# A change to a kernel

A Trainium2 kernel in raw Bass. Each change is traced through the code before it is run; then its result is given, and at the end why.

## The inputs

From the reference program:

~~~python
D_MODEL = 1024
BATCH = 1
SEQ = 512
DEPTH = 1
DEC_BATCH = 8
DEC_SEQ = 16
PAST_LEN = 256
CHUNK = 64
N_META = 16
META_CHUNK = -1
Q_BLOCK = 128
D_CONV = D_MODEL
CONV_W = 3
N_HEADS = 8
D_QK = 64
D_V = 2 * D_QK
D_ATTN = N_HEADS * D_V
PROJ_SIZES = (D_CONV, D_CONV, D_CONV, N_HEADS * 2 * D_QK, N_HEADS * 2 * D_QK, D_ATTN, D_MODEL, D_MODEL)
PROJ_SPLITS = (D_CONV, 2 * D_CONV, 3 * D_CONV, 3 * D_CONV + N_HEADS * 2 * D_QK, 3 * D_CONV + N_HEADS * 4 * D_QK, 3 * D_CONV + N_HEADS * 4 * D_QK + D_ATTN, 3 * D_CONV + N_HEADS * 4 * D_QK + D_ATTN + D_MODEL)
D_PROJ = 3 * D_CONV + N_HEADS * 4 * D_QK + D_ATTN + 2 * D_MODEL
N_GROUPS = 4
EXP_PER_GROUP = 8
N_EXPERTS = N_GROUPS * EXP_PER_GROUP
TOP_K_INNER = 2
D_EXPERT = D_MODEL // 4
ALPHA = (2.0 * DEPTH) ** 0.25
BETA = (8.0 * DEPTH) ** -0.25
LN_EPS = 1e-5
RMS_EPS = 1e-5
kernel_name = 'hybrid_conv_diffattn_hmoe_stream_step'
_drawn_inputs = setup_inputs
def setup_inputs(seed: int = 0) -> dict:
    key = jax.random.key(seed)
    ks = jax.random.split(key, 24)
    nrm = jax.random.normal
    f32 = jnp.float32
    return {
        'x_prompt': nrm(ks[0], (BATCH, SEQ, D_MODEL), f32),
        'x_sample': nrm(ks[1], (DEC_BATCH, DEC_SEQ, D_MODEL), f32),
        'cache_k': nrm(ks[2], (DEPTH, DEC_BATCH, N_META + PAST_LEN, N_HEADS, 2 * D_QK), f32),
        'cache_v': nrm(ks[3], (DEPTH, DEC_BATCH, N_META + PAST_LEN, N_HEADS, D_V), f32),
        'state_conv': nrm(ks[4], (DEPTH, DEC_BATCH, CONV_W - 1, D_CONV), f32),
        'meta_tokens': nrm(ks[5], (N_META, D_MODEL), f32),
        'w_in': nrm(ks[6], (DEPTH, D_MODEL, D_PROJ), f32) * D_MODEL ** -0.5,
        'conv_w': nrm(ks[7], (DEPTH, CONV_W, D_CONV), f32) * CONV_W ** -0.5,
        'lambda_qk': nrm(ks[8], (DEPTH, 4, D_QK), f32) * 0.1,
        'subln_g': 1.0 + 0.02 * nrm(ks[9], (DEPTH, D_V), f32),
        'w_branch': nrm(ks[10], (DEPTH, 2, D_CONV, D_MODEL), f32) * D_CONV ** -0.5,
        'w_out': nrm(ks[11], (DEPTH, D_MODEL, D_MODEL), f32) * (D_MODEL ** -0.5 * BETA),
        'ln1_g': 1.0 + 0.02 * nrm(ks[12], (DEPTH, D_MODEL), f32),
        'ln1_b': 0.02 * nrm(ks[13], (DEPTH, D_MODEL), f32),
        'w_group': nrm(ks[14], (DEPTH, D_MODEL, N_GROUPS), f32) * D_MODEL ** -0.5,
        'b_group': 0.01 * nrm(ks[15], (DEPTH, N_GROUPS), f32),
        'w_router': nrm(ks[16], (DEPTH, D_MODEL, N_EXPERTS), f32) * D_MODEL ** -0.5,
        'b_router': 0.01 * nrm(ks[17], (DEPTH, N_EXPERTS), f32),
        'w_gate_up': nrm(ks[18], (DEPTH, N_EXPERTS, D_MODEL, 2 * D_EXPERT), f32) * D_MODEL ** -0.5,
        'w_down': nrm(ks[19], (DEPTH, N_EXPERTS, D_EXPERT, D_MODEL), f32) * (D_EXPERT ** -0.5 * BETA),
        'ln2_g': 1.0 + 0.02 * nrm(ks[20], (DEPTH, D_MODEL), f32),
        'ln2_b': 0.02 * nrm(ks[21], (DEPTH, D_MODEL), f32),
    }
def setup_inputs(seed=0):
    import zlib
    import numpy as np
    out = dict(_drawn_inputs(seed))
    spreads = {}
    factors = {'subln_g': 6.148, 'b_group': 174.034, 'b_router': 8.0, 'ln2_g': 25.573, 'ln2_b': 23.831}
    for name, (base, spread) in spreads.items():
        noise = np.random.default_rng([zlib.crc32(name.encode()), seed]).standard_normal(out[name].shape)
        drawn = base * np.exp(spread * noise) if base else spread * noise
        out[name] = jnp.asarray(drawn.astype(out[name].dtype))
    for name, factor in factors.items():
        out[name] = (out[name] * factor).astype(out[name].dtype)
    return out
~~~

## The kernel

This version passes the check below. Parts that the changes do not touch are left out, as marked.

~~~python
from contextlib import ExitStack
import concourse.bass as bass
import numpy as np
from concourse import mybir
F32 = mybir.dt.float32
F32R = mybir.dt.float32r
U32 = mybir.dt.uint32
I32 = mybir.dt.int32
ALU = mybir.AluOpType
ACT = mybir.ActivationFunctionType
AX = mybir.AxisListType
P = 128
D = 1024
KT = D // P
META, SEQ, STREAMS, NEW, PAST = 16, 512, 8, 16, 256
SAMPLE = STREAMS * NEW
T = META + SEQ + SAMPLE
TOK = SEQ + SAMPLE
HALF = T // 2
TB = TOK // P
# ... lines 21 to 26 left out
ALPHA = 2.0 ** 0.25
EPS = 1e-5
SCALE = 64 ** -0.5
MASKED = -1e30
EXPERTS, PER_GROUP, GROUPS = 32, 8, 4
DE = 256
SPARE = (2 * TOK) // (P + 1)
BLOCKS = EXPERTS + SPARE
ROUND = 1.5 * 2 ** 23
NONE = 1 << 15
COL = {"h": 0, "bg": D, "cg": 2 * D, "q": 3 * D, "k": 4 * D, "v": 5 * D, "gc": 6 * D, "ga": 7 * D}
UNITS = ["h", "cg", "bg", "gc", "ga", "k", "v", "q"]
NU = len(UNITS)
C_ID, C_SPREAD, C_MASK, C_UPPER = 0, 128, 384, 640
C_GROUP, C_EXPERT, C_BLOCK, C_FIRST, C_SIGN, C_TOKEN, C_COLUMN = 768, 800, 832, 848, 880, 881, 892
# ... lines 42 to 64 left out
def slab(nc, ctx, name, floats):
    base = (nc.sbuf_base + 31) // 32 * 32
    ctx.enter_context(nc.sbuf_tensor(name, [P, floats], F32))
    return lambda name, shape, dt, at: nc.alloc_sbuf_tensor_at(name, shape, dt, offset=base + 4 * at)
def project_and_attend(nc, d, keep):
    with ExitStack() as ctx:
        sb = lambda name, shape, dt=F32: ctx.enter_context(nc.sbuf_tensor(name, shape, dt))
        pb = lambda name, shape: ctx.enter_context(nc.psum_tensor(name, shape, F32))
        sem = lambda name: ctx.enter_context(nc.semaphore(name))
        yc, ya, const = keep["yc"], keep["ya"], keep["const"]
# ... lines 75 to 114 left out
        ident = const[:, C_ID:C_ID + P]
# ... lines 116 to 129 left out
        exp_done = [s["exp_done0"], s["exp_done1"]]
# ... lines 131 to 152 left out
        def columns(u, half):
            first, w = (0, HALF) if UNITS[u] in ("h", "cg", "k", "v") else (META, TOK // 2)
# ... lines 155 to 217 left out
        def _(pe):
# ... lines 219 to 251 left out
            def unit(i, u, attend):
                n = NU * i + u
                pe.wait_ge(s["split_lo"], n + 1)
                first = u == 0 and not attend
# ... lines 256 to 303 left out
            def turn_cache(i, f):
                if f % 2 == 0:
                    bank, full, free, n = bank_t, "t_full", "t_free", fill_t(i, f // 2)
                else:
                    bank, full, free, n = bank_o, "o_full", "o_free", fill_o(i, f // 2) + 1
# ... lines 309 to 437 left out
        def _(act):
# ... lines 439 to 519 left out
            def take_rows(i, n):
                if n == 0:
                    wait(act, s["kv_stored"], 96 * i)
                rows = (k_rows, v_rows)[n]
# ... lines 524 to 530 left out
                which = "kv"[n]
# ... lines 532 to 633 left out
        def _(v):
# ... lines 635 to 775 left out
            def split_head(k):
                v.wait_ge(s["ya_hi_done"], k + 1)
                v.tensor_tensor(ya_lo[:, k], ya[:, k], ya_hi[:, k].bitcast(F32), ALU.subtract).then_inc(s["ya_lo_done"], 1)
            def evict_branch(br, m, par):
                n = BRANCH[br] + m
                v.wait_ge(s["gate_ready"], KT * br + m + 1)
                for half in range(2):
# ... lines 783 to 785 left out
                    v.tensor_tensor(to, bank_u[half][:, 0:TOK // 2], gate[:, par, cols], ALU.mult).then_inc(evicted[half], 1)
            def norm_and_evict(i):
                n = BRANCH[0] + NU - 1
                v.wait_ge(s["o_free"], fill_o(i, O_NORM) + 2)
                for half in range(2):
# ... lines 791 to 794 left out
                    v.tensor_tensor(one(yc, NU - 1, cols), bank_u[half][:, 0:TOK // 2], gate[:, (NU - 1) % 2, cols], ALU.mult).then_inc(evicted[half], 1)
# ... lines 796 to 853 left out
            def second_branch(q, par, end):
# ... lines 855 to 859 left out
                if end:
                    v.wait_ge(s["gate_ready"], 2 * KT)
                    for half in range(2):
                        cols = slice(TOK // 2 * half, TOK // 2 * (half + 1))
                        v.wait_ge(s["half_done"], 2 * (BRANCH[1] + m) + half + 1)
                        v.tensor_tensor(gated[:, cols], bank_u[half][:, 0:TOK // 2], gate[:, par, cols], ALU.mult).then_inc(evicted[half], 1)
                        v.drain()
                        v.tensor_tensor(one(yc, m, cols), gated[:, cols], one(yc, m, cols), ALU.add).then_inc(s["merged_done"], 1)
# ... lines 868 to 872 left out
                v.tensor_tensor(one(yc, m), gated, one(yc, m), ALU.add).then_inc(s["merged_done"], 1)
                v.wait_ge(s["merged_hi"], m + 1)
                v.tensor_tensor(one(x_lo, m), one(yc, m), one(x_hi, m).bitcast(F32), ALU.subtract)
            turns(v, body, second_branch)
def route(nc, d, keep):
    with ExitStack() as ctx:
# ... lines 879 to 884 stand in the diff
        w_raw = [keep["w_out_raw"][:, k, :] for k in range(2)]
        w_raw += keep["w_out_late"] + [up[:, 2 * k:2 * k + 2, :].rearrange("p a n -> p (a n)") for k in range(3)]
        w_hi, w_lo = (keep[n][:].rearrange("p (k n) -> p k n", n=D) for n in ("w_hi_space", "w_lo_space"))
        x_rows = sb("rx_rows", [P, 2, D])
        free = keep["ya"][:].rearrange("p k t -> p (k t)")
        pre, hT = free[:, 0:2 * D].rearrange("p (b n) -> p b n", n=D), free[:, 2 * D:3 * D].rearrange("p (k c) -> p k c", k=KT)
        ln_g, ln_b = free[:, 3 * D:4 * D], free[:, 4 * D:5 * D]
        w_router, b_router = sb("w_router_sb", [P, KT, 36]), sb("b_router_sb", [P, 36])
        stats, mv, scratch, eps = sb("stats", [P, 12]), sb("mv", [P, 2]), sb("scratch1", [P, 4]), sb("eps1", [P, 1])
        logits = sb("logits", [P, EXPERTS])
        group8, top8, idx8 = sb("group8", [P, 8]), sb("top8", [P, 8]), sb("idx8", [P, 8], U32)
        group_f, picks = sb("group_f", [P, 1]), sb("picks", [P, TB, 2])
        masked, both = sb("masked", [P, EXPERTS]), sb("both", [P, TB, EXPERTS])
# ... lines 898 to 908 stand in the diff
        bank_table = bank[1][0]
        tile_logits = lambda b: bank_l[:, 64 * b:64 * b + 36] if b < TB - 1 else bank_h[0][:, 0:36]
        w_loaded, rows_in = keep["w_out_in"], keep["rows_in"]
        x_loaded, h_stored = ([sem(f"{n}{x}") for x in range(2)] for n in ("x_loaded", "h_stored"))
        small_in, split_hi, split_lo, out_done, taken = (sem(n) for n in ("small_in", "split_hi", "split_lo", "out_done", "taken"))
        var_ready, root_done, h_ready, h_turned, h_taken, logits_done, logits_taken = (sem(n) for n in (
# ... lines 915 to 921 stand in the diff
                sp.dma_start(w_raw[k], d["w_out"][0, P * k:P * (k + 1), :]).then_inc(w_loaded[k], 16)
            for k in range(2, 4):
                sp.dma_start(x_rows[:, k - 2], d["x_prompt"][0, P * (k - 2):P * (k - 1), :]).then_inc(x_loaded[k - 2], 16)
            sp.dma_start(column[:], d["const"][:, C_COLUMN:C_END]).then_inc(small_in, 16)
            sp.dma_start(ln_g, d["ln1_g"].to_broadcast((P, D))).then_inc(small_in, 16)
            sp.dma_start(ln_b, d["ln1_b"].to_broadcast((P, D))).then_inc(small_in, 16)
# ... lines 928 to 936 left out
            for b in range(2, TB):
                src = d["x_prompt"][0, P * b:P * (b + 1), :] if b < QB else d["x_sample"].rearrange("s q d -> (s q) d")
                sp.wait_ge(taken, b - 1)
# ... lines 940 to 942 left out
                sp.dma_start(d["h_rows"][P * b:P * (b + 1), :], h[:, b, :]).then_inc(h_stored[b % 2], 16)
# ... lines 944 to 949 stand in the diff
            def out_rows(b):
                wait(pe, taken, b - 1)
                for k in range(KT):
                    if k == 6 and b > 0:
                        turn_h(b - 1)
                    rows = slice(P * b, P * (b + 1))
# ... lines 956 to 982 left out
            def prefix(b):
                pe.wait_ge(both_ready, b + 1)
                pe.matmul(bank_c[:, EXPERTS * b:EXPERTS * (b + 1)], const[:, C_UPPER:C_UPPER + P], both[:, b, :],
                          start=(b == 0), stop=True, skip_group_check=True)
                out = bank_c[:, EXPERTS * (b + 1):EXPERTS * (TB + 1)].rearrange("p (t e) -> p t e", e=EXPERTS)
                pe.matmul(out, ones[:], both[:, b:b + 1, :].to_broadcast((P, TB - b, EXPERTS)),
                          start=False, stop=True, skip_group_check=True).then_inc(prefixed, 1)
            def table(b):
                pe.wait_ge(placed, 2 * (b + 1))
# ... lines 992 to 1001 stand in the diff
            for b in range(TB):
                out_rows(b)
# ... lines 1004 to 1009 left out
            pe.wait_ge(taken, TB - 1)
# ... lines 1011 to 1015 left out
            keep_busy(5)
            prefix(TB - 2)
            table(2)
            keep_busy(6)
            prefix(TB - 1)
# ... lines 1021 to 1027 stand in the diff
                act.wait_ge(w_loaded[k], 16)
                act.copy(w_hi[:, k], w_raw[k]).then_inc(split_hi, 1)
            up_raw, down_raw, (up_hi, _), (down_hi, _) = keep["up_raw"][0], keep["down_raw"][0], keep["up_parts"], keep["down_parts"]
            def split_up(x):
                act.copy(up_hi[:, 2 * x:2 * x + 2, :], up_raw[:, 2 * x:2 * x + 2, :]).then_inc(keep["up_hi_done"], 1)
            act.wait_ge(consts_done, 1)
            for b in range(TB):
# ... lines 1035 to 1039 left out
                act.wait_ge(var_ready, b + 1)
                act.activation(scratch[:, 0:1], mv[:, 1:2], ACT.Sqrt, bias=eps[:, 0:1], scale=1.0).then_inc(root_done, 1)
                for half in range(2):
                    act.wait_ge(h_turned, 2 * b + half + 1)
                    wait(act, logits_done, b)
                    act.copy(hT[:, 4 * half:4 * half + 4, :], bank_h[half][:].rearrange("p (k c) -> p k c", k=4)).then_inc(h_taken, 1)
# ... lines 1046 to 1048 left out
            for x in range(2):
                act.copy(down_hi[:, 0, x, :], down_raw[:, x, :]).then_inc(keep["down_hi_done"], 1)
# ... lines 1051 to 1069 stand in the diff
            g.wait_ge(out_done, TB)
            g.memset(keep["rows"][:], 0.0)
# ... lines 1072 to 1074 left out
            g.wait_ge(token_ready, 1)
            for j in range(2):
                g.indirect_dma_start(out=keep["rows"][:, j, :], out_offset=None, in_=d["h_rows"],
                                     in_offset=bass.IndirectOffsetOnAxis(ap=token[:, j:j + 1], axis=0),
                                     bounds_check=TOK - 1, oob_is_err=False).then_inc(rows_in[j], 16)
        def vector(v):
            for k in range(KT):
                v.wait_ge(split_hi, k + 1)
                v.tensor_tensor(w_lo[:, k], w_raw[k], w_hi[:, k].bitcast(F32), ALU.subtract).then_inc(split_lo, 1)
# ... lines 1084 to 1091 stand in the diff
            def norm(b):
                v.wait_ge(out_done, b + 1)
                v.wait_ge(x_loaded[b % 2], 16 * (b // 2 + 1))
                p = pre[:, b % 2, :]
                for strip, cols in enumerate(halves):
                    last = v.scalar_tensor_tensor(p[:, cols], x_rows[:, b % 2, cols], ALPHA, bank[b % 2][strip][:], ALU.mult, ALU.add)
                last.then_inc(taken, 1)
# ... lines 1099 to 1102 left out
                v.bn_aggr(mv[:], stats[:]).then_inc(var_ready, 1)
# ... lines 1104 to 1106 left out
                v.wait_ge(root_done, b + 1)
                v.reciprocal(scratch[:, 1:2], scratch[:, 0:1])
                v.drain()
                for cols in halves:
                    v.scalar_tensor_tensor(h[:, b, cols], p[:, cols], scratch[:, 1:2], ln_b[:, cols], ALU.mult, ALU.add).then_inc(h_ready, 1)
            def pick(b):
                v.wait_ge(logits_done, b + 1)
                v.tensor_tensor(group8[:, 0:GROUPS], tile_logits(b)[:, 0:GROUPS], b_router[:, 0:GROUPS], ALU.add)
                v.tensor_tensor(logits[:], tile_logits(b)[:, GROUPS:GROUPS + EXPERTS], b_router[:, GROUPS:GROUPS + EXPERTS], ALU.add).then_inc(logits_taken, 1)
# ... lines 1116 to 1130 left out
                v.tensor_tensor(shifted[:, b, 4:5], top8[:, 1:2], top8[:, 0:1], ALU.subtract).then_inc(shifted_ready, 1)
                v.drain()
                v.tensor_copy(picks[:, b, :], idx8[:, 0:2]).then_inc(picked, 1)
# ... lines 1134 to 1137 left out
                v.tensor_tensor(both[:, b, :], hot[:, 0, b, :], hot[:, 1, b, :], ALU.add).then_inc(both_ready, 1)
            def select(b0, b1):
# ... lines 1140 to 1146 left out
                for b in range(b0, b1):
                    for x in range(2):
                        v.tensor_scalar(place[:, b, x, :], column[:], rank[:, x, b:b + 1], None, ALU.is_equal).then_inc(placed, 1)
# ... lines 1150 to 1153 left out
                    select(b - 2, b - 1)
                pick(b - 1)
# ... lines 1156 to 1179 stand in the diff
                            const[0:1, C_FIRST + 1:C_FIRST + TB].rearrange("p (a x) -> p a x", a=1).to_broadcast((1, EXPERTS, TB - 1)), ALU.is_gt)
            v.drain()
            v.tensor_reduce(spare_f[:], above_count[:], AX.XY, ALU.add)
            v.drain()
            v.tensor_copy(eid[:, SPARE:SPARE + 1], spare_f[:]).then_inc(keep["spare_counted"], 1)
            (up_hi, up_lo) = keep["up_parts"]
            for x in range(3):
# ... lines 1187 to 1192 stand in the diff
        sb = lambda name, shape, dt=F32: ctx.enter_context(nc.sbuf_tensor(name, shape, dt))
        sem = lambda name: keep["sem"]("e_" + name)
        const, eid = keep["const"], keep["eid"]
        ident = const[:, C_ID:C_ID + P]
        up_raw, down_raw, (up_hi, up_lo), (down_hi, down_lo) = keep["up_raw"], keep["down_raw"], keep["up_parts"], keep["down_parts"]
        rows, y_rows = keep["rows"], keep["y_rows"]
# ... lines 1199 to 1205 stand in the diff
        rows_in, y_stored = keep["rows_in"], two("y_stored")
        up_in, down_in, up_hi_done, up_lo_done, down_hi_done, down_lo_done = (
            keep[n] for n in ("up_in", "down_in", "up_hi_done", "up_lo_done", "down_hi_done", "down_lo_done"))
        (up_used, down_used, x_turned, x_hi_done, x_lo_done,
         silu_done, act_done, a_turned, a_hi_done, a_lo_done, y_taken) = (sem(n) for n in (
             "up_used", "down_used", "x_turned",
             "x_hi_done", "x_lo_done", "silu_done", "act_done", "a_turned", "a_hi_done", "a_lo_done", "y_taken"))
        spare_laid, spare_table, spare_ready = (sem(n) for n in ("spare_laid", "spare_table", "spare_ready"))
# ... lines 1214 to 1224 left out
        hot, over, column = keep["hot"], keep["over"], keep["column"]
        free = y_rows[:].rearrange("p a n -> p (a n)")
        cut = lambda at, n: free[:, at:at + n]
        place = cut(0, 2 * TB * P).rearrange("p (n b c) -> p n b c", n=2, c=P)
        of_spare = cut(1280, 4 * TB * SPARE).rearrange("p (n b x) -> p n b x", n=2, b=TB)
        extra, ends, starts, zeros = (cut(1460 + EXPERTS * x, EXPERTS) for x in range(4))
        rank, first, lap, row, none = (cut(1588 + 10 * x, 10).rearrange("p (n b) -> p n b", n=2) for x in range(5))
        ids = cut(1638, 2 * TB).rearrange("p (n b) -> p n b", n=2)
        empty = cut(1648, 2 * SPARE)
# ... lines 1234 to 1237 left out
        def all_blocks(eng, stretch, lay_out_spare):
            eng.wait_ge(keep["spare_counted"], 1)
# ... lines 1240 to 1244 left out
        def sync(sp):
# ... lines 1246 to 1260 left out
            def stretch(j0, j1):
                keep["spare"] = j0 > 0
                run(sp, body, j0, j1)
                sp.wait_ge(y_stored[0], 16 * ((j1 + 1) // 2))
                sp.wait_ge(y_stored[1], 16 * (j1 // 2))
            all_blocks(sp, stretch, lambda: sp.wait_ge(spare_ready, 1))
        def gpsimd(g):
            def gather(j):
                wait(g, x_turned, 2 * (j - 1))
                g.indirect_dma_start(out=rows[:, j % 2, :], out_offset=None, in_=d["h_rows"],
                                     in_offset=bass.IndirectOffsetOnAxis(ap=token[:, j:j + 1], axis=0),
# ... lines 1272 to 1280 stand in the diff
                for j in range(j0, j1):
                    if j + 3 < j1:
# ... lines 1283 to 1286 left out
                g.wait_ge(y_stored[0], 16 * ((j1 + 1) // 2))
                g.wait_ge(y_stored[1], 16 * (j1 // 2))
            all_blocks(g, stretch, lambda: g.wait_ge(spare_ready, 1))
        def tensor(pe):
            def turn_rows(j, n, par):
                pe.wait_ge(rows_in[par], 16 * (n + 1))
# ... lines 1293 to 1309 left out
            def turn_act(j):
                pe.wait_ge(act_done, j + 1)
                wait(pe, a_lo_done, j)
                for k in range(2):
                    last = pe.transpose(bank_a[:, P * k:P * (k + 1)], act_rows[:, P * k:P * (k + 1)], ident)
                last.then_inc(a_turned, 1)
# ... lines 1316 to 1321 stand in the diff
                        cols = slice(512 * strip, 512 * (strip + 1))
                        pe.matmul(bank_d[:, cols], aT_hi[:, k, :], down_hi[:, par, k, cols], start=(k == 0), stop=False)
                        pe.matmul(bank_d[:, cols], aT_hi[:, k, :], down_lo[:, par, k, cols], start=False, stop=False)
                        last = pe.matmul(bank_d[:, cols], aT_lo[:, k, :], down_hi[:, par, k, cols], start=False, stop=(k == 1))
# ... lines 1326 to 1333 left out
            def stretch(j0, j1):
# ... lines 1335 to 1338 left out
                if j0 == 0:
                    keep["keep_busy"](4)
                if j0 == 0:
                    for j in range(j1):
                        body(j, j // 2, j % 2, j == 0, j1 - 1 - j)
                else:
# ... lines 1345 to 1353 stand in the diff
                    for n in range(2):
                        last = pe.matmul(bank_x[0][:, 0:2 * SPARE], place[:, n, b, :], of_spare[:, n, b, :],
# ... lines 1356 to 1358 left out
        def scalar(act):
            def split_up(j, n, par, parts=range(4)):
                act.wait_ge(up_in[par], 16 * (n + 1))
                for x in parts:
                    wait(act, up_used, 4 * j - 3 + x)
                    act.copy(up_hi[:, 2 * x:2 * x + 2, :], up_raw[par][:, 2 * x:2 * x + 2, :]).then_inc(up_hi_done, 1)
            def split_down(j, n, par):
                act.wait_ge(down_in[par], 16 * (n + 1))
                for x in range(2):
                    wait(act, down_used, 2 * j - 3 + x)
                    act.copy(down_hi[:, par, x, :], down_raw[par][:, x, :]).then_inc(down_hi_done, 1)
            def take_rows(j, par):
                for half in range(2):
                    act.wait_ge(x_turned, 2 * j + half + 1)
                    act.copy(xT_hi[:, par, 4 * half:4 * half + 4, :], bank_x[half][:].rearrange("p (k c) -> p k c", k=4)).then_inc(x_hi_done, 1)
# ... lines 1374 to 1380 stand in the diff
                if left > 0:
                    split_up(j + 1, n + 1 if par else n, 1 - par, range(3))
# ... lines 1383 to 1392 left out
                act.copy(aT_hi[:], bank_a[:, 0:2 * P].rearrange("p (k c) -> p k c", k=2)).then_inc(a_hi_done, 1)
# ... lines 1394 to 1401 left out
        def vector(v):
            def split_up(j, par, parts=range(4)):
                for x in parts:
                    v.wait_ge(up_hi_done, 4 * j + x + 1)
                    s = slice(2 * x, 2 * x + 2)
                    v.tensor_tensor(up_lo[:, s, :], up_raw[par][:, s, :], up_hi[:, s, :].bitcast(F32), ALU.subtract).then_inc(up_lo_done, 1)
            def take_rows(j, par):
                for half in range(2):
                    v.wait_ge(x_hi_done, 2 * j + half + 1)
                    s = slice(4 * half, 4 * half + 4)
                    v.tensor_tensor(xT_lo[:, par, s, :], bank_x[half][:].rearrange("p (k c) -> p k c", k=4), xT_hi[:, par, s, :].bitcast(F32),
                                    ALU.subtract).then_inc(x_lo_done, 1)
            def body(j, n, par, first, left):
                for x in range(2):
                    v.wait_ge(down_hi_done, 2 * j + x + 1)
                    v.tensor_tensor(down_lo[:, par, x, :], down_raw[par][:, x, :], down_hi[:, par, x, :].bitcast(F32), ALU.subtract).then_inc(down_lo_done, 1)
# ... lines 1418 to 1427 left out
                v.tensor_tensor(aT_lo[:], bank_a[:, 0:2 * P].rearrange("p (k c) -> p k c", k=2), aT_hi[:].bitcast(F32), ALU.subtract).then_inc(a_lo_done, 1)
# ... lines 1429 to 1436 left out
            def lay_out_spare():
                for par in range(2):
                    v.wait_ge(y_stored[par], 16 * (EXPERTS // 2))
# ... lines 1440 to 1462 left out
                v.scalar_tensor_tensor(row, lap, -float(P), rank, ALU.mult, ALU.add)
                v.scalar_tensor_tensor(first, lap, -1.0, first, ALU.add, ALU.add)
                v.drain()
                v.tensor_tensor(row, row, none, ALU.add)
                v.drain()
# ... lines 1468 to 1476 stand in the diff
                                const[0:1, C_BLOCK:C_BLOCK + SPARE].rearrange("p (j a) -> p j a", a=1).to_broadcast((1, SPARE, EXPERTS)), ALU.is_le)
                v.drain()
                v.tensor_reduce(eid_f[0:1], compare[0:1], AX.X, ALU.add)
                v.drain()
                v.tensor_scalar(eid_f[0:1], eid_f[0:1], float(EXPERTS - 1), None, ALU.min)
                v.drain()
                v.tensor_copy(eid[:, 0:SPARE], eid_f[0:1])
                v.wait_ge(spare_table, 1)
# ... lines 1485 to 1491 stand in the diff
        return {"sync": sync, "tensor": tensor, "scalar": scalar, "gpsimd": gpsimd, "vector": vector}
def combine(nc, d, keep):
# ... lines 1494 to 1564 stand in the diff
                if b < LAST:
                    v.sem_inc(scaled, 1)
                else:
                    for cols in halves:
                        v.scalar_tensor_tensor(y[:, cols], y[:, cols], scratch[:, b, 1:2], ln_b[:, cols], ALU.mult, ALU.add).then_inc(last_ready, 1)
# ... lines 1570 to 1574 left out
def program(nc, d):
    with ExitStack() as ctx:
        sb = lambda name, shape, dt=F32: ctx.enter_context(nc.sbuf_tensor(name, shape, dt))
        x_place = slab(nc, ctx, "x_slab", 2 * KT * T)
# ... lines 1579 to 1589 stand in the diff
            keep[name] = [sem(f"{name}{x}") for x in range(count)]
        for name in ("up_hi_done", "up_lo_done", "down_hi_done", "down_lo_done"):
            keep[name] = sem(name)
# ... lines 1593 to 1602 stand in the diff
        banks = ctx.enter_context(nc.psum_tensor("banks", [P, 8 * 512], F32))
        keep["ps"] = lambda x, n=1: banks[:, 512 * x:512 * (x + n)]
        keep["rows_in"] = [sem("rows_in0"), sem("rows_in1")]
        with nc.sbuf_tensor("hot", [P, 2, TB, EXPERTS], F32) as hot, nc.sbuf_tensor("over", [P, TB + 1, EXPERTS], F32) as over, \
                nc.sbuf_tensor("column", [P, P], F32) as column, \
                nc.sbuf_tensor("first_up", [P, KT, 512], F32) as up, nc.sbuf_tensor("first_down", [P, 2, D], F32) as down, \
                nc.sbuf_tensor("w_hi_space", [P, KT * D], F32R) as w_hi, nc.sbuf_tensor("w_lo_space", [P, KT * D], F32R) as w_lo:
# ... lines 1610 to 1658 left out
~~~

## The check

Each version is built for the chip and then run in the instruction-level simulator with its race detector on. The run must end, and the outputs must be finite and agree with the reference within bounds. A version can fail by a data race, a semaphore race, a deadlock, NaN or inf, wrong values, a read of memory that it has not written, or a refusal by the build. The simulator fills memory that was never written with NaN and refuses most reads of bytes that still belong to an earlier tile.

## Change 1, to the kernel above

~~~diff
--- before.py
+++ after.py
@@ -879,6 +879,7 @@
         sb = lambda name, shape, dt=F32: ctx.enter_context(nc.sbuf_tensor(name, shape, dt))
         sem = lambda name: keep["sem"]("r_" + name)
         m_hi, m_lo, const, h = keep["x_hi"], keep["x_lo"], keep["const"], keep["h"]
+        row_weight = keep["row_weight"]
         eid, hot, over, expd, weights, soft = keep["eid"], keep["hot"], keep["over"], keep["expd"], keep["weights"], keep["soft"]
         ident = const[:, C_ID:C_ID + P]
         up, down = keep["up_raw"][0], keep["down_raw"][0]
@@ -898,11 +899,11 @@
         shifted = sb("shifted", [P, TB, 8])
         ones = sb("ones1", [P, P])
         above_count, spare_f = sb("above_count", [1, EXPERTS, TB - 1]), sb("spare_f", [1, 1])
-        column, choice_id = keep["column"], sb("choice_id", [P, 2 * TB])
+        column, token_id = keep["column"], sb("token_id", [P, TB])
         work, rank = sb("work", [P, 2, 2, EXPERTS]), sb("rank", [P, 2, TB])
-        place, of_block = sb("place", [P, TB, 2, P]), sb("of_block", [P, TB, 2, 2 * EXPERTS])
-        empty = sb("empty", [P, 2 * EXPERTS])
-        choice, token = keep["choice"], keep["token"]
+        place, of_block, of_weight = sb("place", [P, TB, 2, P]), sb("of_block", [P, TB, 2, EXPERTS]), sb("of_weight", [P, TB, 2, EXPERTS])
+        empty = sb("empty", [P, EXPERTS])
+        token = keep["token"]
         ps = keep["ps"]
         bank = [[ps(0), ps(1)], [ps(6), ps(5)]]
         bank_h, bank_l, bank_c = [ps(2), ps(3)], ps(4), ps(7)
@@ -915,7 +916,8 @@
             "var_ready", "root_done", "h_ready", "h_turned", "h_taken", "logits_done", "logits_taken"))
         picked, shifted_ready, both_ready, prefixed, blocks_placed, placed, table_done, token_ready, consts_done = (sem(n) for n in (
             "picked", "shifted_ready", "both_ready", "prefixed", "blocks_placed", "placed", "table_done", "token_ready", "consts_done"))
-        exp_done, weights_ready = sem("exp_done"), sem("weights_ready")
+        exp_done, weights_ready, weights_laid, token_taken, weights_turned = (sem(n) for n in (
+            "exp_done", "weights_ready", "weights_laid", "token_taken", "weights_turned"))
         SMALL = 16 * 7
         def sync(sp):
             for k in range(5, KT):
@@ -944,6 +946,8 @@
             sp.wait_ge(h_ready, 2 * TB)
             sp.dma_start(d["h_rows"][P * (TB - 1):TOK, :], h[:, TB - 1, :]).then_inc(h_stored[(TB - 1) % 2], 16)
             load_expert(1)
+            for b in range(TB):
+                sp.dma_start(d["f_rows"][P * b:P * (b + 1), :], h[:, b, :]).then_inc(keep["f_stored"], 16)
             sp.dma_start(keep["ln2_g"], d["ln2_g"].to_broadcast((P, D))).then_inc(keep["ln2_in"], 16)
             sp.dma_start(keep["ln2_b"], d["ln2_b"].to_broadcast((P, D))).then_inc(keep["ln2_in"], 16)
         def tensor(pe):
@@ -992,10 +996,18 @@
                 if b < TB - 1:
                     pe.wait_ge(blocks_placed, b + 1)
                 for n in range(2):
-                    last = pe.matmul(bank_table[:, 0:2 * EXPERTS], place[:, b, n, :], of_block[:, b, n, :],
+                    last = pe.matmul(bank_table[:, 0:EXPERTS], place[:, b, n, :], of_block[:, b, n, :],
                                      start=(b == 0 and n == 0), stop=(b == TB - 1 and n == 1))
                 if b == TB - 1:
                     last.then_inc(table_done, 1)
+            def weight_table():
+                pe.wait_ge(weights_laid, 1)
+                pe.wait_ge(token_taken, 1)
+                for b in range(TB):
+                    for n in range(2):
+                        last = pe.matmul(bank_table[:, 0:EXPERTS], place[:, b, n, :], of_weight[:, b, n, :],
+                                         start=(b == 0 and n == 0), stop=(b == TB - 1 and n == 1))
+                last.then_inc(weights_turned, 1)
             def keep_busy(n):
                 for _ in range(n):
                     pe.matmul(ps(5), w_lo[:, KT - 1, 0:P], w_lo[:, KT - 1, 0:512], start=True, stop=True)
@@ -1021,7 +1033,9 @@
             keep_busy(4)
             table(TB - 2)
             table(TB - 1)
-            keep_busy(22)
+            keep_busy(11)
+            weight_table()
+            keep_busy(3)
             keep["keep_busy"] = keep_busy
         def scalar(act):
             for k in range(KT):
@@ -1051,19 +1065,17 @@
             act.wait_ge(shifted_ready, TB)
             act.activation(expd[:], shifted[:], ACT.Exp).then_inc(exp_done, 1)
             act.wait_ge(weights_ready, 1)
-            act.activation(keep["diag_alpha"], ident, ACT.Copy, scale=ALPHA)
             for b in range(TB):
                 for n in range(2):
-                    last = act.activation(keep["diag"][:, b, n, :], ident, ACT.Copy, scale=weights[:, n, b:b + 1])
-            last.then_inc(keep["diag_ready"], 1)
+                    last = act.activation(of_weight[:, b, n, :], hot[:, n, b, :], ACT.Copy, scale=weights[:, n, b:b + 1])
+            last.then_inc(weights_laid, 1)
             act.activation(scratch[:, 2:3], scratch[:, 0:1], ACT.Silu)
         def gpsimd(g):
             def blocks(b):
                 g.wait_ge(picked, b + 1)
                 for n in range(2):
-                    for x, which in enumerate((TB * n + b, b)):
-                        last = g.tensor_scalar(of_block[:, b, n, EXPERTS * x:EXPERTS * (x + 1)], const[:, C_EXPERT:C_EXPERT + EXPERTS],
-                                               picks[:, b, n:n + 1], choice_id[:, which:which + 1], ALU.is_equal, ALU.mult)
+                    last = g.tensor_scalar(of_block[:, b, n, :], const[:, C_EXPERT:C_EXPERT + EXPERTS],
+                                           picks[:, b, n:n + 1], token_id[:, b:b + 1], ALU.is_equal, ALU.mult)
                 last.then_inc(blocks_placed, 1)
             for b in range(TB - 2):
                 blocks(b)
@@ -1084,8 +1096,8 @@
             v.memset(ones[:], 1.0)
             v.memset(group8[:], MASKED)
             v.memset(shifted[:], 0.0)
-            v.tensor_scalar(choice_id[:], const[:, C_TOKEN:C_TOKEN + 2 * TB], 1.0, None, ALU.add)
-            v.memset(keep["eps2"], EPS)
+            v.tensor_scalar(token_id[:], const[:, C_TOKEN:C_TOKEN + TB], 1.0, None, ALU.add)
+            v.memset(keep["eps2"], EPS / ALPHA ** 2)
             v.memset(eps[:], EPS).then_inc(consts_done, 1)
             v.wait_ge(small_in, SMALL)
             halves = [slice(512 * x, 512 * (x + 1)) for x in range(2)]
@@ -1156,24 +1168,23 @@
             pick(TB - 1)
             b = TB - 1
             for n in range(2):
-                for x, which in enumerate((TB * n + b, b)):
-                    v.tensor_scalar(of_block[:, b, n, EXPERTS * x:EXPERTS * (x + 1)], const[:, C_EXPERT:C_EXPERT + EXPERTS],
-                                    picks[:, b, n:n + 1], choice_id[:, which:which + 1], ALU.is_equal, ALU.mult)
+                v.tensor_scalar(of_block[:, b, n, :], const[:, C_EXPERT:C_EXPERT + EXPERTS],
+                                picks[:, b, n:n + 1], token_id[:, b:b + 1], ALU.is_equal, ALU.mult)
             select(TB - 2, TB)
             v.wait_ge(exp_done, 1)
             v.tensor_reduce(soft[:, 0, :], expd[:, :, 0:GROUPS], AX.X, ALU.add)
             v.tensor_scalar(soft[:, 1, :], expd[:, :, 4], 1.0, None, ALU.add)
             v.drain()
-            v.tensor_tensor(soft[:, 2, :], soft[:, 0, :], soft[:, 1, :], ALU.mult)
+            v.scalar_tensor_tensor(soft[:, 2, :], soft[:, 0, :], ALPHA, soft[:, 1, :], ALU.mult, ALU.mult)
             v.drain()
             v.reciprocal(weights[:, 0, :], soft[:, 2, :])
             v.drain()
             v.tensor_tensor(weights[:, 1, :], weights[:, 0, :], expd[:, :, 4], ALU.mult).then_inc(weights_ready, 1)
             v.wait_ge(table_done, 1)
-            v.tensor_scalar(empty[:], bank_table[:, 0:2 * EXPERTS], 0.0, float(NONE), ALU.is_equal, ALU.mult)
+            v.tensor_scalar(empty[:], bank_table[:, 0:EXPERTS], 0.0, float(NONE), ALU.is_equal, ALU.mult)
             v.drain()
-            v.scalar_tensor_tensor(token[:, 0:EXPERTS], bank_table[:, EXPERTS:2 * EXPERTS], -1.0, empty[:, EXPERTS:2 * EXPERTS], ALU.add, ALU.add).then_inc(token_ready, 1)
-            v.scalar_tensor_tensor(choice[:, 0:EXPERTS], bank_table[:, 0:EXPERTS], -1.0, empty[:, 0:EXPERTS], ALU.add, ALU.add)
+            v.scalar_tensor_tensor(token[:, 0:EXPERTS], bank_table[:, 0:EXPERTS], -1.0, empty[:], ALU.add, ALU.add).then_inc(token_ready, 1)
+            v.sem_inc(token_taken, 1)
             v.tensor_copy(over[:], bank_c[:, 0:EXPERTS * (TB + 1)].rearrange("p (b e) -> p b e", e=EXPERTS))
             v.drain()
             v.tensor_tensor(above_count[:], over[0:1, TB:TB + 1, :].rearrange("p a e -> p e a").to_broadcast((1, EXPERTS, TB - 1)),
@@ -1187,6 +1198,8 @@
                 t = slice(2 * x, 2 * x + 2)
                 v.wait_ge(keep["up_hi_done"], x + 1)
                 v.tensor_tensor(up_lo[:, t, :], keep["up_raw"][0][:, t, :], up_hi[:, t, :].bitcast(F32), ALU.subtract).then_inc(keep["up_lo_done"], 1)
+            v.wait_ge(weights_turned, 1)
+            v.tensor_copy(row_weight[:, 0:EXPERTS], bank_table[:, 0:EXPERTS]).then_inc(keep["row_weight_ready"], 1)
         return {"sync": sync, "tensor": tensor, "scalar": scalar, "gpsimd": gpsimd, "vector": vector}
 def run_experts(nc, d, keep):
     with ExitStack() as ctx:
@@ -1199,7 +1212,7 @@
         xT_hi, xT_lo = sb("xT_hi", [P, 2, KT, P], F32R), sb("xT_lo", [P, 2, KT, P], F32R)
         silu, act_rows = sb("silu", [P, DE]), sb("act_rows", [P, DE])
         aT_hi, aT_lo = sb("aT_hi", [P, 2, P], F32R), sb("aT_lo", [P, 2, P], F32R)
-        choice, token = keep["choice"], keep["token"]
+        token, row_weight, weights = keep["token"], keep["row_weight"], keep["weights"]
         ps = keep["ps"]
         bank_g, bank_x, bank_a, bank_d = [ps(0), ps(1)], [ps(2), ps(3)], ps(4), ps(6, 2)
         two = lambda n: [sem(n + "0"), sem(n + "1")]
@@ -1272,9 +1285,13 @@
                                      bounds_check=TOK - 1, oob_is_err=False).then_inc(rows_in[j % 2], 16)
             def scatter(j):
                 g.wait_ge(y_taken, j + 1)
-                g.indirect_dma_start(out=d["y_choice"], out_offset=bass.IndirectOffsetOnAxis(ap=choice[:, j:j + 1], axis=0),
+                if j == 0:
+                    g.wait_ge(keep["f_stored"], 16 * TB)
+                else:
+                    g.wait_ge(y_stored[(j - 1) % 2], 16 * ((j + 1) // 2))
+                g.indirect_dma_start(out=d["f_rows"], out_offset=bass.IndirectOffsetOnAxis(ap=token[:, j:j + 1], axis=0),
                                      in_=y_rows[:, j % 2, :], in_offset=None,
-                                     bounds_check=2 * TOK - 1, oob_is_err=False).then_inc(y_stored[j % 2], 16)
+                                     bounds_check=TOK - 1, oob_is_err=False, compute_op=ALU.add).then_inc(y_stored[j % 2], 16)
             def stretch(j0, j1):
                 for j in range(j0 if j0 else 2, j0 + 3):
                     gather(j)
@@ -1316,6 +1333,8 @@
             def down(j, par):
                 pe.wait_ge(a_lo_done, j + 1)
                 wait(pe, y_taken, j)
+                if isinstance(j, int) and j == 0:
+                    pe.wait_ge(keep["row_weight_ready"], 1)
                 for k in range(2):
                     pe.wait_ge(down_lo_done, 2 * j + k + 1)
                     for strip in range(2):
@@ -1345,9 +1364,6 @@
                     run(pe, body, j0, j1)
                 down(j1 - 1, (j1 - 1) % 2)
                 pe.wait_ge(y_taken, j1)
-                pe.wait_ge(keep["diag_ready"], 1)
-                for b in range(4):
-                    keep["residual"](pe, b)
             def lay_out_spare():
                 pe.wait_ge(spare_laid, 1)
                 for b in range(TB):
@@ -1374,7 +1390,9 @@
             def store(j, par, n):
                 act.wait_ge(down_used, 2 * j + 2)
                 wait(act, y_stored[par], 16 * n)
-                act.copy(y_rows[:, par, :], bank_d[:]).then_inc(y_taken, 1)
+                if isinstance(j, int) and j == 0:
+                    act.wait_ge(keep["row_weight_ready"], 1)
+                act.activation(y_rows[:, par, :], bank_d[:], ACT.Copy, scale=row_weight[:, bass.ds(j, 1)]).then_inc(y_taken, 1)
             def body(j, n, par, first, left):
                 if not isinstance(j, int) or j > 0:
                     split_down(j, n, par)
@@ -1468,9 +1486,9 @@
                 for b in range(TB):
                     for n in range(2):
                         v.tensor_scalar(place[:, n, b, :], column[:], row[:, n, b:b + 1], None, ALU.is_equal)
-                        for x, which in enumerate((n, 0)):
+                        for x, value in enumerate((weights[:, n, b:b + 1], ids[:, 0, b:b + 1])):
                             v.tensor_scalar(of_spare[:, n, b, SPARE * x:SPARE * (x + 1)], const[:, C_BLOCK:C_BLOCK + SPARE],
-                                            first[:, n, b:b + 1], ids[:, which, b:b + 1], ALU.is_equal, ALU.mult)
+                                            first[:, n, b:b + 1], value, ALU.is_equal, ALU.mult)
                 v.drain()
                 v.sem_inc(spare_laid, 1)
                 v.tensor_tensor(compare[0:1], ends[0:1].rearrange("p (a e) -> p a e", a=1).to_broadcast((1, SPARE, EXPERTS)),
@@ -1485,7 +1503,7 @@
                 v.tensor_scalar(empty, bank_x[0][:, 0:2 * SPARE], 0.0, float(NONE), ALU.is_equal, ALU.mult)
                 v.drain()
                 v.scalar_tensor_tensor(token[:, EXPERTS:BLOCKS], bank_x[0][:, SPARE:2 * SPARE], -1.0, empty[:, SPARE:2 * SPARE], ALU.add, ALU.add)
-                v.scalar_tensor_tensor(choice[:, EXPERTS:BLOCKS], bank_x[0][:, 0:SPARE], -1.0, empty[:, 0:SPARE], ALU.add, ALU.add)
+                v.tensor_copy(row_weight[:, EXPERTS:BLOCKS], bank_x[0][:, 0:SPARE])
                 v.drain()
                 v.sem_inc(spare_ready, 2)
             all_blocks(v, stretch, lay_out_spare)
@@ -1494,71 +1512,55 @@
     with ExitStack() as ctx:
         sb = lambda name, shape, dt=F32: ctx.enter_context(nc.sbuf_tensor(name, shape, dt))
         sem = lambda name: keep["sem"]("c_" + name)
-        h = keep["h"]
         ln_g, ln_b, small_in = keep["ln2_g"], keep["ln2_b"], keep["ln2_in"]
-        diag, diag_alpha = keep["diag"], keep["diag_alpha"]
         stats, mv, scratch, eps = keep["stats2"], keep["mv2"], keep["scratch2"], keep["eps2"]
-        picked = sb("picked", [P, TB, 2, D])
-        bank_y = [keep["ps"](2 * x, 2) for x in range(4)]
-        picked_in = [[sem(f"picked_in{b}{n}") for n in range(2)] for b in range(TB)]
-        summed, var_ready, root_done, taken, scaled, rescaled, y_ready, last_ready, y_stored = (sem(n) for n in (
-            "summed", "var_ready", "root_done", "taken", "scaled", "rescaled", "y_ready", "last_ready", "y_stored"))
+        rows, out = sb("sum_rows", [P, TB, D]), sb("out_rows", [P, TB, D])
+        rows_in = [sem(f"rows_in{b}") for b in range(TB)]
+        var_ready, root_done, scaled, rescaled, y_ready, last_ready, y_stored = (sem(n) for n in (
+            "var_ready", "root_done", "scaled", "rescaled", "y_ready", "last_ready", "y_stored"))
         halves = [slice(512 * x, 512 * (x + 1)) for x in range(2)]
         LAST = TB - 1
         def sync(sp):
             for b in range(TB):
-                for n in range(2):
-                    sp.dma_start(picked[:, b, n, :], d["y_choice"][TOK * n + P * b:TOK * n + P * (b + 1), :]).then_inc(picked_in[b][n], 16)
+                sp.dma_start(rows[:, b, :], d["f_rows"][P * b:P * (b + 1), :]).then_inc(rows_in[b], 16)
             for b in range(LAST):
                 sp.wait_ge(y_ready, b + 1)
-                sp.dma_start(d["y_prompt"][0, P * b:P * (b + 1), :], picked[:, b, 0, :]).then_inc(y_stored, 16)
+                sp.dma_start(d["y_prompt"][0, P * b:P * (b + 1), :], out[:, b, :]).then_inc(y_stored, 16)
             for x, cols in enumerate(halves):
                 sp.wait_ge(last_ready, x + 1)
-                sp.dma_start(d["y_sample"].rearrange("s q d -> (s q) d")[:, cols], picked[:, LAST, 0, cols]).then_inc(y_stored, 16)
+                sp.dma_start(d["y_sample"].rearrange("s q d -> (s q) d")[:, cols], out[:, LAST, cols]).then_inc(y_stored, 16)
             sp.wait_ge(y_stored, 16 * (TB + 1))
-        def residual(pe, b):
-            for cols in halves:
-                pe.matmul(bank_y[b % 4][:, cols], diag_alpha, h[:, b, cols], start=True, stop=True, skip_group_check=True)
-        keep["residual"] = residual
         def tensor(pe):
-            for b in range(TB):
-                if b >= 4:
-                    pe.wait_ge(taken, b - 3)
-                    residual(pe, b)
-                for x, cols in enumerate(halves):
-                    for n in range(2):
-                        pe.wait_ge(picked_in[b][n], 16)
-                        last = pe.matmul(bank_y[b % 4][:, cols], diag[:, b, n, :], picked[:, b, n, cols], start=False, stop=(n == 1), skip_group_check=True)
-                    last.then_inc(summed, 1)
+            pass
         def scalar(act):
             for b in range(TB):
                 act.wait_ge(var_ready, b + 1)
                 act.activation(scratch[:, b, 0:1], mv[:, b, 1:2], ACT.Sqrt, bias=eps, scale=1.0).then_inc(root_done, 1)
                 if b < LAST:
                     act.wait_ge(scaled, b + 1)
-                    y = picked[:, b, 0, :]
+                    y = out[:, b, :]
                     act.activation(y, y, ACT.Copy, scale=scratch[:, b, 1:2]).then_inc(rescaled, 1)
         def gpsimd(g):
             g.wait_ge(small_in, 32)
             for b in range(LAST):
-                y = picked[:, b, 0, :]
+                y = out[:, b, :]
                 g.wait_ge(rescaled, b + 1)
                 g.tensor_tensor(y, y, ln_b, ALU.add).then_inc(y_ready, 1)
         def vector(v):
             def sums(b):
+                v.wait_ge(rows_in[b], 16)
                 for x, cols in enumerate(halves):
-                    v.wait_ge(summed, 2 * b + x + 1)
-                    v.bn_stats(stats[:, b, 6 * x:6 * x + 6], bank_y[b % 4][:, cols])
+                    v.bn_stats(stats[:, b, 6 * x:6 * x + 6], rows[:, b, cols])
                 v.drain()
                 v.bn_aggr(mv[:, b, :], stats[:, b, :]).then_inc(var_ready, 1)
                 v.drain()
             def center(b):
-                y = picked[:, b, 0, :]
+                y = out[:, b, :]
                 if b < LAST:
-                    v.scalar_tensor_tensor(y, bank_y[b % 4], mv[:, b, 0:1], ln_g, ALU.subtract, ALU.mult).then_inc(taken, 1)
+                    v.scalar_tensor_tensor(y, rows[:, b, :], mv[:, b, 0:1], ln_g, ALU.subtract, ALU.mult)
                 else:
                     for cols in halves:
-                        v.scalar_tensor_tensor(y[:, cols], bank_y[b % 4][:, cols], mv[:, b, 0:1], ln_g[:, cols], ALU.subtract, ALU.mult)
+                        v.scalar_tensor_tensor(y[:, cols], rows[:, b, cols], mv[:, b, 0:1], ln_g[:, cols], ALU.subtract, ALU.mult)
                 v.wait_ge(root_done, b + 1)
                 v.reciprocal(scratch[:, b, 1:2], scratch[:, b, 0:1])
                 v.drain()
@@ -1579,11 +1581,11 @@
         x_hi, x_lo = x_place("x_hi", [P, KT, T], F32R, 0), x_place("x_lo", [P, KT, T], F32R, KT * T)
         keep = {"x_hi": x_hi, "x_lo": x_lo, "const": sb("const_sb", [P, C_COLUMN]), "yc": sb("yc", [P, KT, TOK]), "ya": sb("ya", [P, KT, TOK]),
                 "weights": sb("weights", [P, 2, TB]), "soft": sb("soft", [P, 3, TB]), "expd": sb("expd", [P, TB, 8]), "eid": sb("eid", [1, SPARE + 1], I32),
-                "choice": sb("choice", [P, BLOCKS], U32), "token": sb("token", [P, BLOCKS], U32)}
+                "row_weight": sb("row_weight", [P, BLOCKS]), "token": sb("token", [P, BLOCKS], U32)}
         keep["h"] = keep["yc"][:].rearrange("p k t -> p (k t)").rearrange("p (b n) -> p b n", n=D)
         d["gates"] = nc.dram_tensor("gates", [2, KT, P, TOK], F32).ap()
         d["h_rows"] = nc.dram_tensor("h_rows", [TOK, D], F32).ap()
-        d["y_choice"] = nc.dram_tensor("y_choice", [2 * TOK, D], F32).ap()
+        d["f_rows"] = nc.dram_tensor("f_rows", [TOK, D], F32).ap()
         sem = lambda name: ctx.enter_context(nc.semaphore(name))
         keep["w_out_raw"] = sb("w_out_raw", [P, 2, D])
         for name, count in (("w_out_in", KT), ("up_in", 2), ("down_in", 2)):
@@ -1593,10 +1595,8 @@
         free = keep["ya"][:].rearrange("p k t -> p (k t)")
         keep["w_out_late"] = [free[:, D * k:D * (k + 1)] for k in range(3)]
         keep.update(ln2_g=free[:, 0:D], ln2_b=free[:, D:2 * D], ln2_in=sem("ln2_in"))
-        late = free[:, 3 * D:5 * D]
         small = sb("small2", [P, TB * 18 + 1])
-        keep.update(diag=late[:, 0:2 * TB * P].rearrange("p (b n c) -> p b n c", b=TB, n=2), diag_alpha=late[:, 2 * TB * P:2 * TB * P + P],
-                    diag_ready=sem("diag_ready"), spare_counted=sem("spare_counted"), sem=sem,
+        keep.update(f_stored=sem("f_stored"), row_weight_ready=sem("row_weight_ready"), spare_counted=sem("spare_counted"), sem=sem,
                     stats2=small[:, 0:12 * TB].rearrange("p (b x) -> p b x", b=TB), mv2=small[:, 12 * TB:14 * TB].rearrange("p (b x) -> p b x", b=TB),
                     scratch2=small[:, 14 * TB:18 * TB].rearrange("p (b x) -> p b x", b=TB), eps2=small[:, 18 * TB:18 * TB + 1])
         project_and_attend(nc, d, keep)
~~~

### Trace

1. The hunks, in order.
 - Route setup: `row_weight` replaces `choice`. `of_block` shrinks to [P,5,2,32], `of_weight` of the same shape is new, `choice_id` [P,10] becomes `token_id` [P,5], and `empty` halves.
 - Semaphores `weights_laid`, `token_taken` and `weights_turned` are added.
 - SP copies h into DRAM `f_rows` with five DMAs on `f_stored`.
 - PE: `table` is 32 columns wide. `weight_table` reuses `bank_table` (= `bank[1][0]` = `ps(6)`). keep_busy(22) becomes 11, then the table, then 3.
 - ACT fills `of_weight` in place of `diag`.
 - Pool and DVE fill the narrower `of_block`. `eps2` is EPS/ALPHA². `soft[2]` gains ALPHA.
 - DVE: `token` comes from columns 0:32, then `v.sem_inc(token_taken, 1)`. Later it copies `row_weight` and signals `row_weight_ready`.
 - Experts: scatter accumulates into `f_rows` by token in a chain, store scales by `row_weight`, down(0) waits for `row_weight_ready`, and the residual matmuls go.
 - Spare layout: the first half of `of_spare` carries weights.
 - Combine: loads `rows`, writes `out`, and PE does nothing.
 - Program: names and DRAM tensors change, and diag storage goes.

2. Algebra. Is the norm the same? Before, the sum was ALPHA·h + Σw·y. Now it is h + Σ(w/ALPHA)·y, since `soft[2]` = soft0·ALPHA·soft1 and `weights[0]` is its reciprocal. `weights[1]` = `weights[0]`·expd inherits the factor. The variance shrinks by ALPHA², and `EPS / ALPHA ** 2` matches. The result is equal.

3. Empty slots. A zero table entry gives token = 0 − 1 + 32768 = 32767, above `TOK - 1` = 639, so the scatter drops it. Valid entries hold id+1, giving the id. The two picks of a token are different experts, so no index repeats within one block. The Trainium skill's DMA page warns that a repeated index in one accumulating scatter loses addends; this layout does not repeat one.

4. Order on `f_rows`. `scatter(0)` waits for f_stored ≥ 80, and five DMAs give 80. j=1 waits for y_stored[0] ≥ 16 (scatter 0). j=2 waits for y_stored[1] ≥ 16·(3//2) = 16 (scatter 1). j=17 waits for y_stored[0] ≥ 144, which is the nine scatters 0,2,..,16. j=31 waits for y_stored[0] ≥ 256, the sixteen even ones. j=32 waits for y_stored[1] ≥ 256. Each accumulate starts after the previous has fully landed. The final reads follow `sp.wait_ge(y_stored[0], 16 * ((j1 + 1) // 2))` and its twin on the same SP queue.

5. Source h. The five SP copies follow `sp.wait_ge(h_ready, 2 * TB)`, so all ten halves are written. The old kernel kept h valid until the later residual, and the new reads come earlier.

6. Weight operands. ACT waits for `weights_ready`, which the second weights write carries; the first was drained before it. `hot` was written by DVE before that increment. ACT Copy with a [P,1] scale is legal. PE then waits for `weights_laid`, carried by the last ACT write. `place` is written in `select`, and `table` waited for all of it. Five tiles times two picks accumulate with one start at (0,0), which is one group in `ps(6)`.

7. Reuse of `ps(6)`. `weight_table` opens with `start=True` on `bank_table[:, 0:EXPERTS]`. The earlier contents are read by two DVE instructions: `tensor_scalar(empty[:], bank_table...)`, followed by a drain, and `scalar_tensor_tensor(token[:, 0:EXPERTS], bank_table[:, 0:EXPERTS], ...).then_inc(token_ready, 1)`. Which wait of PE holds it behind the second read? `weights_laid` comes from ACT after `weights_ready`, and DVE raises that before `v.wait_ge(table_done, 1)`. It therefore says nothing about the read. `token_ready` is carried by the read, but only Pool waits for it. That leaves `pe.wait_ge(token_taken, 1)`.

8. What raises `token_taken`? It is `v.sem_inc(token_taken, 1)`, a standalone semaphore instruction with no `v.drain()` between it and the read. The PSUM page of the Trainium skill counts semaphore ops as sequencer-only: the sequencer waits for earlier instructions to be dispatched, not completed. An increment standing alone right after an engine instruction, with neither a wait nor a drain between them, is no completion signal. The other printed standalone increments obey this: `v.drain()` precedes `v.sem_inc(spare_laid, 1)`, `v.sem_inc(spare_ready, 2)` and `v.sem_inc(scaled, 1)`.

9. Does another path close it? keep_busy(11) and the waits of PE before it are time, not order. PE waits for `prefixed`-side inputs and `placed` earlier, all before `table_done`. The next DVE instruction copies `bank_c` = `ps(7)` and signals nothing to PE before the table. So the PE write of `ps(6)` and the DVE read of the same 32 columns have no ordering edge. The same bank and quadrants are touched too, which the chip treats as a collision.

10. Later use of the bank. DVE's `tensor_copy(row_weight...)` waits for `weights_turned`, carried by the last matmul. PE's down(0) writes `bank_d` = `ps(6,2)` only after `row_weight_ready`, which that copy carries. This use is ordered.

11. Deadlock? DVE waits for `weights_turned` after three up_lo splits. PE needs only weights, tokens and its dummy matmuls before that table, and the fourth split follows the copy. down(0) needs nothing that DVE holds back before the copy. No cycle appears.

12. Spare weights. `row_weight[:, EXPERTS:BLOCKS]` is copied, drained, then `spare_ready` rises. ACT's store of block 32 follows down_used ← PE ← rows_in ← gather ← `spare_ready`. `ids[:, 0]` is the token id for both picks. A register offset in `row_weight[:, bass.ds(j, 1)]` depends on loops left out, and nothing printed forbids it.

13. Combine. `out` is first written by DVE after `rows_in[b]`, whose DMA follows all scatters; each scatter follows `y_taken`. The two buffers total what `picked` held. ACT reads `out` after `reciprocal`, drain, `sem_inc(scaled)`.

14. Weighing. The accumulate chain, the math and the space hold. The one open place is the read of `bank_table` released by an undrained `sem_inc`. If the detector follows completion rather than issue, it should report the PE write against the DVE read of `ps(6)`. The doubt is whether it credits the bare increment with the preceding instruction. The forecast is a data race.

Verdict before the run: it fails with a data race (chance of passing: 36 in 100).

### Result

The version failed with a data race.

~~~text
PsumBankConflict: PSUM bank conflict (core 0): PE WRITE(banks) and the earlier DVE READ(banks) both use PSUM bank 6, partitions 0-31, and nothing orders them: the earlier instruction is DVE instruction #988 and engine PE is only synchronized with DVE instructions through #987.
Prior Instruction I-9162 : DVE TensorScalarPtr out=[dt.uint32@token_set:[[41, 128], [1, 32]]] in=[dt.float32@banks_set+3072:[[4096, 128], [1, 32]], -1, dt.float32@empty_set:[[32, 128], [1, 32]]] op0=AluOpType.add reverse0=False op1=AluOpType.add reverse1=False apply_transpose=False is_tensor_scalar_addr=False is_scalar_tensor_tensor=True is_tensor_tensor_scan=False negate_second_output=False  update:S[r_token_ready]++1
Current Instruction I-5480 :  PE Matmult wait:S[r_token_taken]>=1 out=[dt.float32@banks_set+3072:[[4096, 128], [1, 32]]] in=[dt.float32@of_weight_set:[[320, 128], [1, 32]], dt.float32@place_set:[[1280, 128], [1, 128]]] start_tensor_calc=True stop_tensor_calc=False tile_size=(128, 128) tile_position=(0, 0) 
~~~

## Trying a fix

Steps 8 and 9 found it. Prior DVE I-9162, DVE #988, is the `token` read with `r_token_ready`; PE is synchronized only through #987. The bare `v.sem_inc(token_taken, 1)` does not cover #988, so PE's I-5480 is unordered on bank 6. A drain must precede the increment.

~~~diff
--- before.py
+++ after.py
@@ -1185,4 +1185,5 @@
             v.drain()
             v.scalar_tensor_tensor(token[:, 0:EXPERTS], bank_table[:, 0:EXPERTS], -1.0, empty[:], ALU.add, ALU.add).then_inc(token_ready, 1)
+            v.drain()
             v.sem_inc(token_taken, 1)
             v.tensor_copy(over[:], bank_c[:, 0:EXPERTS * (TB + 1)].rearrange("p (b e) -> p b e", e=EXPERTS))
~~~

The drain completes both reads of `bank_table` before `token_taken` rises, so the first matmul of `weight_table` is ordered behind them. It adds no semaphore, count or space, and DVE waits there on nothing from PE, so no deadlock arises. The standalone `spare_laid`, `spare_ready` and `scaled` increments already follow drains. The remaining risk is a fault later in the experts or the combine that this stop hid, for instance in left-out loops. Chance of passing: 80 in 100.

The patched version passed the check.

The run confirms that an increment behind a drain orders the second read of `bank_table` before `weight_table`; the patched version was not run on a chip. It cures the fault and keeps the whole change. DVE now also finishes that read before its copy into `over`. Another place to mend was PE's wait, which could name `token_ready`, the semaphore that the read itself carries.

## Why change 1 failed

The deciding rule is on the PSUM page of the Trainium skill: an increment signals completion when it is attached to the producing engine instruction or put on a drain, since semaphore ops run on the sequencer.

Before the change nothing printed in `route` wrote this bank after these two reads. PE's next printed write there was in `down`, behind `pe.wait_ge(a_lo_done, j + 1)`, which DVE raises well after these reads, with drains in between.

A chip is exposed too: the same page says that a TensorE write and a VectorE read in one bank and quadrant at the same time raise `PSUM_COLLISION` and can return wrong data. How often the short window is hit was not run.

The trace in hindsight. The forecast was right. Steps 7 and 8 decided it: the first showed that `token_taken` is the only wait of PE that could cover the second read, the second that its increment stands bare after that read. The result settles the doubt of step 14: the checker does not credit the bare increment with the instruction before it. Recounted, the waits of step 4 hold (80, 16, 16, 144, 256, 256). Step 12 left the loops behind `bass.ds(j, 1)` open, and step 6 takes the writes of `hot` partly from left-out lines. The patched version, which keeps the accumulate chain, the scaled weights and the new combine, passed in the simulator.

To carry over. When a change reuses a PSUM bank behind a new semaphore, check that the increment is attached to the last reader or to a later engine instruction of the same engine, or follows a drain or a wait that covers the reader. A bare `sem_inc` right after that reader does not say that the read has finished.
